# A change to a kernel

A Trainium2 kernel in raw Bass. Each change is traced through the code before it is run; then its result is given, and at the end why.

## The inputs

From the reference program:

~~~python
D_MODEL = 1024
BATCH = 1
SEQ = 256
DEPTH = 1
HG_HEADS = 8
HG_DK = 128
HG_DV = D_MODEL // HG_HEADS
HG_CHUNK = 32
NSA_HEADS = 8
NSA_GROUPS = 2
NSA_REP = NSA_HEADS // NSA_GROUPS
NSA_DK = 128
NSA_DV = 128
CMP_BLOCK = 32
CMP_STRIDE = 16
CMP_HIDDEN = 128
SLC_BLOCK = 64
SLC_TOPK = 16
WINDOW = 512
Q_BLOCK = 64
FORCE_SCORE = 1e4
REL_BUCKETS = 32
REL_MAX_DIST = 128
N_GROUPS = 4
EXP_PER_GROUP = 8
N_EXPERTS = N_GROUPS * EXP_PER_GROUP
TOPK_IN_GROUP = 2
D_EXPERT = D_MODEL // 2
MOE_BLOCK = 128
ALPHA = (2 * DEPTH) ** 0.25
BETA = (8 * DEPTH) ** -0.25
SPLITS = (HG_HEADS * HG_DK, HG_HEADS * HG_DK, HG_HEADS * HG_DV, HG_HEADS * HG_DV,
          NSA_HEADS * NSA_DK,
          NSA_GROUPS * NSA_DK, NSA_GROUPS * NSA_DV,
          NSA_GROUPS * NSA_DK, NSA_GROUPS * NSA_DV,
          NSA_GROUPS * NSA_DK, NSA_GROUPS * NSA_DV,
          3 * NSA_HEADS, D_MODEL, D_MODEL)
D_IN = sum(SPLITS)
N_MEM = 256
HEAD_DIM = 64
ATT_HEADS = 4
CONV_WIDTH = 384
def setup_inputs(seed=0):
    out = dict(first_inputs(seed))
    for name, value in second_inputs(seed + 1).items():
        if name != "x":
            out[name + "_2"] = value
    return out
def setup_inputs(seed=0):
    import zlib
    import numpy as np
    out = dict(_drawn_inputs(seed))
    spreads = {}
    factors = {'b_in': 4.49,
     'hg_lb_logits': 2.859,
     'hg_norm_w': 3.356,
     'cmp_pos_k': 8.0,
     'cmp_w1_k': 3.097,
     'cmp_b1_k': 64.0,
     'cmp_pos_v': 7.038,
     'cmp_b1_v': 8.0,
     'router_grp_b': 8.0,
     'router_exp_b': 3.375,
     'norm_mem_g_2': 8.0,
     'conv_b_2': 25.287,
     'conv_ln_b_2': 51.697,
     'k_k_2': 43.848,
     'lnx_g_2': 13.402,
     'lnx_b_2': 64.0,
     'conv_ln_g_2': 8.0,
     'k_a_2': 2.706,
     'norm_ffn_g_2': 6.839,
     'r_k_2': 2.795}
    for name, (base, spread) in spreads.items():
        noise = np.random.default_rng([zlib.crc32(name.encode()), seed]).standard_normal(out[name].shape)
        drawn = base * np.exp(spread * noise) if base else spread * noise
        out[name] = __import__('jax').numpy.asarray(drawn.astype(out[name].dtype))
    for name, factor in factors.items():
        out[name] = (out[name] * factor).astype(out[name].dtype)
    return out
~~~

## The kernel

This version passes the check below. Parts that the changes do not touch are left out, as marked.

~~~python
from contextlib import ExitStack
import numpy as np
import concourse.bass as bass
from concourse import mybir
F32 = mybir.dt.float32
ALU = mybir.AluOpType
ACT = mybir.ActivationFunctionType
AX = mybir.AxisListType
P = 128
D = 1024
KC = D // P
T = 256
# ... lines 13 to 17 left out
BANKS = 8
# ... lines 19 to 28 left out
    cols, at = {}, 0
# ... lines 30 to 91 left out
def build(nc, A, out):
    with ExitStack() as ctx:
        def sb(name, n):
            return ctx.enter_context(nc.sbuf_tensor(name, [P, n], F32))
        sems = {}
        def S(name):
            if name not in sems:
                sems[name] = ctx.enter_context(nc.semaphore(name))
            return sems[name]
# ... lines 101 to 106 left out
        AR = sb("arena", 10 * 2048)
# ... lines 108 to 113 left out
        ps = ctx.enter_context(nc.psum_tensor("ps", [P, BANKS * 512], F32))
# ... lines 115 to 118 left out
        def arena(i, n=1):
            return AR[:, i * 2048:(i + n) * 2048]
# ... lines 121 to 130 left out
        plan, at = {}, 0
# ... lines 132 to 136 left out
        def bank(j, n=512, rows=P):
            return ps[0:rows, (j % BANKS) * 512:(j % BANKS) * 512 + n]
# ... lines 139 to 279 left out
                return p[:, 768 + NBLK * t:768 + NBLK * t + NBLK]
            o = 256 * t + (kind - 1) * n
            return p[:, o:o + n]
        def probT(h, i):
            o = (h % 2) * 1024 + i * 128
            return arena(1)[:, o:o + 128]
        def jU(h, t):
            return J("head", t if h == 0 else 2 + 3 * (h - 1) + t)
        def jO(h):
            return J("head", 3 * h + 4 if h < HEADS - 1 else 3 * h + 2)
        nsa = [("scores", 0, i) for i in range(3)]
        for h in range(HEADS):
            if h + 1 < HEADS:
                nsa += [("scores", h + 1, i) for i in range(3)]
            if h + 2 < HEADS:
                nsa.append(("gate", h + 2, 0))
            nsa += [("ada", i, 0) for i in ADA_BEFORE[h]]
            nsa += [("out", h, i) for i in range(2)]
            nsa += [("ada", i, 0) for i in ADA_WITHIN[h]]
            nsa.append(("out", h, 2))
        def jS(h, i):
            return J("nsa", nsa.index(("scores", h, i)))
        def jG(i):
            return J("mg0", i) if i < 2 else J("nsa", nsa.index(("gate", i, 0)))
        def jT(h, i):
            return J("nsa", nsa.index(("out", h, i)))
        def jA(i):
            return J("nsa", nsa.index(("ada", i, 0)))
        ones_row = ident[0:1, 0:1].to_broadcast([1, P])
        logitT = arena(4)[0:36, 0:256]
        scoreT = arena(7)[0:NE2, 1024:1280]
        def small(o, n):
            return v3(rt[:, 512 + o:512 + o + TT * n], TT)
        lg, oh4, el2, oh1, oh2, comb = (small(o, n) for o, n in ((0, 36), (72, 4), (80, 32), (144, 32), (208, 32), (272, 32)))
        rt_exp = small(336, 4)
        gmax, gkm, m1, m2, rt_d = (rt[:, 856 + 2 * i:858 + 2 * i] for i in range(5))
        combT = arena(4)[0:NE1, 0:256]
        chosen, ones1, place = (arena(9)[0:NE1, 256 * i:256 * i + 256] for i in range(3))
# ... lines 318 to 324 stand in the diff
            eng.wait_ge(S("spread_ready"), 1)
            return eng.value_load(compact[0:1, 0:1], min_val=0, max_val=1)
        def all_out_heads(eng):
            for h in range(HEADS):
                is_out(eng, jO(h))
        memn, memT = v3(arena(3), TT), v3(arena(7), KC)
        xn2 = v3(arena(6), TT)
        kmT, vm = v3(vv[:, 0:512], 2), v3(vv[:, 512:1024], 2)
        qa = v3(AR[:, 17280:17792], 2)
        def c3(o, n=256):
            return v3(AR[:, o:o + 3 * n], 3)
        PR = v3(AR[:, 8448:11544], 12)
        CA, CS = c3(16512), c3(13232)
        wide = ((N2 - 1) % RING) * TILE + 2048
        CU = ring[:, wide:wide + 3 * 288].rearrange("p (a b) -> p a b", a=3)
        PF = v3(AR[:, 0:3072], 12)
        R_, K_, V_ = PF[:, 0:3], PF[:, 3:6], PF[:, 6:9]
        KKn, GG, BON, YY = c3(3072), c3(5376), c3(6144), c3(6912)
        MIX = hT
        CV = MIX[:, 2:5, :]
        SG = [c3(3840), ring[:, wide + 1242:wide + 2010].rearrange("p (a b) -> p a b", a=3)]
        AA = [c3(4608), PF[:, 9:12]]
        KKs = c3(17792)
        TMc = AR[:, 18560:18816]
        VTOK = v3(AR[:, 7680:8448], TT)
        late4, late5 = ((N2 - 1 + k) % RING * TILE for k in (2, 3))
        lags = ring[:, late4:late4 + 12 * 284].rearrange("p (g n) -> p g n", g=12)
        tapc = AR[:, 20352:20448]
        taps = [v3(a, n) for a, n in ((AR[:, 11904:13184], 40), (ring[:, wide - 1920:wide - 128], 56))]
        front = [AR[:, 8448:11136], ring[:, late5:late5 + 2688]]
        KKIN, PIN, KIN, PEND, KEND = ([v3(f[:, o:o + 384], 3) for f in front] for o in (0, 1152, 1536, 1920, 2304))
        RIN = [[v3(f[:, 384 + 384 * i:768 + 384 * i], 3) for i in range(2)] for f in front]
        BI, BP, CUM = PEND, KEND, PIN
        RHS = [v3(AR[:, 11136:11904], HEADS6), v3(ring[:, late5 + 2688:late5 + 3456], HEADS6)]
        PTOK = [AR[:, 14208:14592], AR[:, 14592:14976]]
        KTOK = [AR[:, 14976:15360], AR[:, 15360:15744]]
        WU = [v3(ring[:, late4 + 768 * d:late4 + 768 * d + 768], HEADS6) for d in range(2)]
        GB = [v3(ring[:, late4 + 1536 + 768 * d:late4 + 2304 + 768 * d], NC4) for d in range(2)]
# ... lines 363 to 381 left out
        def dbanks(d):
            return ps[:, 2048 * d:2048 * d + 2048].rearrange("p (b n) -> p b n", b=4)
        def dbank(d, b, o, n):
            return ps[:, 2048 * d + 512 * b + o:2048 * d + 512 * b + o + n]
# ... lines 386 to 394 left out
        HT2 = arena(4)[:, 0:512]
# ... lines 396 to 414 left out
        def _(sp):
# ... lines 416 to 475 left out
            def tile2(e, m, at):
                name, half = (("w_e_gate_2", 0), ("w_e_up_2", 0), ("w_e_gate_2", 1), ("w_e_up_2", 1),
                              ("w_e_down_2", 0), ("w_e_down_2", 1))[m]
                src = pxk(A[name][e])[:, 4 * half:4 * half + 4, :]
                if name == "w_e_down_2":
                    src = pxk(A[name][e][half * 512:(half + 1) * 512, :])
# ... lines 482 to 504 left out
        def _(pool):
# ... lines 506 to 534 left out
            def rsqrt(dst, src):
                asked[0] += 1
                pool.wait_ge(S("variance_ready"), asked[0])
                half = C("mhalf").to_broadcast([P, src.shape[1]])
                nc.gpsimd.tensor_tensor(dst, src, half, ALU.pow).then_inc(S("rstd_ready"), 1)
# ... lines 540 to 573 left out
            def gather1(turn, at):
                late = not isinstance(turn, int)
                cols = bass.ds(turn * CAP1 + CAP1 * at, CAP1) if late else slice(CAP1 * at, CAP1 * at + CAP1)
# ... lines 577 to 662 left out
        def _(act):
# ... lines 664 to 672 left out
            def parts(j, dst, i):
                is_full(act, j)
                frees(nc.scalar.copy(dst[:, i // 2, (i % 2) * 512:(i % 2) * 512 + 512], bank(j)), j)
# ... lines 676 to 683 left out
            for i, r in enumerate(VROWS):
                is_full(act, J("cols", i))
                frees(nc.scalar.copy(colv[:, i * 128:i * 128 + r], bank(J("cols", i), r)), J("cols", i))
            all_out(act, "cols", 4)
            is_full(act, J("rel"))
            frees(nc.scalar.copy(relsb, bank(J("rel"), rows=HEADS)), J("rel"))
# ... lines 690 to 722 left out
            for i in range(2):
# ... lines 724 to 726 left out
                frees(nc.scalar.copy(hpart[:, i, :], bank(J("part", i), P)), J("part", i))
# ... lines 728 to 732 left out
            frees(nc.scalar.copy(kcmp, bank(J("kcmp"), 30)), J("kcmp"))
            is_full(act, J("vcmp"))
            frees(nc.scalar.copy(vcmp, v3(bank(J("vcmp"), 256, NBLK), 2)), J("vcmp"))
            for j in range(4):
# ... lines 737 to 739 left out
                for t in range(TT):
                    ins = nc.scalar.copy(KT[:, t, 2 * j * P:(2 * j + 2) * P].rearrange("p (h n) -> p h n", h=2),
                                         v4(bank(J("KT", j)), 2, 2)[:, :, t, :])
                frees(ins, J("KT", j))
            for h in range(HEADS):
# ... lines 745 to 749 left out
                ins = nc.scalar.copy(O[:, :, h, :], v3(bank(jO(h), 256), TT))
# ... lines 751 to 770 left out
            def carry(h):
                j = jT(h, 0)
                is_full(act, j)
                nc.scalar.copy(arena(1)[:, (h % 2) * 1024:(h % 2) * 1024 + 256], bank(j, 256))
                frees(nc.scalar.copy(arena(1)[0:NBLK, (h % 2) * 1024 + 256:(h % 2) * 1024 + 512],
                                     ps[0:NBLK, (j % BANKS) * 512 + 256:(j % BANKS) * 512 + 512]), j)
                j = jT(h, 1)
                is_full(act, j)
                frees(nc.scalar.copy(arena(1)[:, (h % 2) * 1024 + 512:(h % 2) * 1024 + 1024], bank(j)), j)
                j = jT(h, 2)
                is_full(act, j)
                frees(nc.scalar.copy(ONT[:, h, :], bank(j, 256)), j)
# ... lines 783 to 797 left out
            for t in range(TT):
                is_full(act, J("vm", t))
                frees(nc.scalar.copy(vm[:, t, :], bank(J("vm", t), 256)), J("vm", t))
# ... lines 801 to 804 left out
                is_full(act, J("h2T", j))
                for i in range(2):
                    k = 2 * j + i
                    ins = nc.scalar.activation(hT[:, k, :], v3(bank(J("h2T", j)), 2)[:, i, :], ACT.Identity,
                                               bias=modc2[:, k:k + 1], scale=modc2[:, 8 + k:9 + k])
                frees(ins, J("h2T", j))
            is_full(act, J("logitT"))
            frees(nc.scalar.copy(logitT, bank(J("logitT"), T, 36)), J("logitT"))
            act.wait_ge(S("route_max"), 1)
            nc.scalar.activation(rt_exp, rt_exp, ACT.Exp).then_inc(S("route_exp"), 1)
            act.wait_ge(S("route_top"), 1)
            nc.scalar.activation(rt_d, rt_d, ACT.Exp).then_inc(S("route_exp"), 1)
            is_full(act, J("combT"))
            frees(nc.scalar.copy(combT, bank(J("combT"), T, NE1)), J("combT"))
            is_full(act, J("km"))
            frees(nc.scalar.copy(kmT, v3(bank(J("km")), 2)), J("km"))
            def silus(turn, at):
                for f in range(4):
                    act.wait_ge(S("up_full"), turn * 4 + (4 * at + f + 1))
                    if not isinstance(turn, int) or at > 0:
                        act.wait_ge(S("hid_ready"), turn * 4 + (4 * (at - 1) + f + 1))
                    nc.scalar.activation(silu[:, f, :], ps[:, f * 512:f * 512 + 256], ACT.Silu)\
                        .then_inc(S("silu_ready"), 1)
            fits = is_compact(act)
            with act.If(fits > 0):
                for b in range(BANKS):
                    act.sem_inc(free[b], 2)
                def gathered(g):
                    act.wait_ge(S("comb1_full"), g)
                    for k in range(4):
                        ins = nc.scalar.activation(XE1[:, k, :], ps[:, 1024 + 128 * k:1152 + 128 * k], ACT.Identity,
                                                   bias=modc2[:, k:k + 1], scale=modc2[:, 8 + k:9 + k])
                    ins.then_inc(S("xe1_ready"), 1)
                def expert(turn, at):
                    m = at % 2
                    act.wait_ge(S("sum1_ready"), turn + (at + 1))
                    nc.scalar.activation(sg1, sum1[0:32], ACT.Silu).then_inc(S("silu1_ready"), 1)
# ... lines 842 to 848 stand in the diff
                with act.Fori(0, NE1 // 4 - 1) as i:
                    gathered(i + 2)
                    for at in range(4):
                        expert(i * 4, 3 + at)
                expert(0, NE1 - 1)
            with act.If(fits < 1):
                for i in range(16):
                    is_full(act, J("comb", i))
                    frees(nc.scalar.copy(WB[:, 2 * i:2 * i + 2, :], v3(bank(J("comb", i)), 2)), J("comb", i))
                silus(0, 0)
                with act.Fori(0, NE1 - 1) as i:
                    silus(i, 1)
            for j in (0, 2):
                is_full(act, J("h3T", j))
                for i in range(2):
                    ins = nc.scalar.activation(hT[:, 2 * j + i, :], v3(bank(J("h3T", j)), 2)[:, i, :], ACT.Copy,
                                               scale=col(0, VA["nmix"] + 2 * j + i))
                frees(ins, J("h3T", j))
            act.wait_ge(S("pads_ready"), 1)
            for j in range(6):
                is_full(act, J("in2", j))
                frees(nc.scalar.copy(PR[:, 2 * j:2 * j + 2, 1:257], v3(bank(J("in2", j)), 2)), J("in2", j))
            act.wait_ge(S("shifted"), 1)
            nc.scalar.activation(PF[:, 9, :], PF[:, 9, :], ACT.Tanh).then_inc(S("tanh_ready"), 1)
            nc.scalar.activation(PF[:, 11, :], PF[:, 11, :], ACT.Sigmoid).then_inc(S("tanh_ready"), 1)
            b = [v3(bank(J("in2b", j)), 2) for j in range(2)]
            is_full(act, J("in2b", 0))
            nc.scalar.copy(CA[:, 2, :], b[0][:, 0, :])
            frees(nc.scalar.activation(CS[:, 0, :], b[0][:, 1, :], ACT.Sigmoid), J("in2b", 0))
            is_full(act, J("in2b", 1))
            frees(nc.scalar.activation(CS[:, 1:3, :], b[1], ACT.Sigmoid), J("in2b", 1))
            def low_rank(name, dst, func, stack_col):
                for i in range(2):
                    j = J(name, i)
                    is_full(act, j)
                    for c in range(2 * i, min(3, 2 * i + 2)):
                        o = bank(j)[:, (c % 2) * 256:(c % 2) * 256 + 256]
                        if func is None:
                            ins = nc.scalar.copy(dst[:, c, :], o)
# ... lines 888 to 909 left out
            for t in range(TT):
                is_full(act, J("vt", t))
                frees(nc.scalar.copy(VTOK[:, t, :], bank(J("vt", t), 384)), J("vt", t))
# ... lines 913 to 915 left out
            frees(nc.scalar.copy(CA[:, 0:2, :], v3(bank(J("ca")), 2)), J("ca"))
            is_full(act, J("qa"))
            frees(nc.scalar.copy(qa, v3(bank(J("qa")), 2)), J("qa"))
# ... lines 919 to 925 left out
            def mcarry(h):
                is_full(act, jM(f"T{h}"))
                frees(nc.scalar.copy(mprobT(h), v3(bank(jM(f"T{h}")), TT)), jM(f"T{h}"))
            def mout(i):
                is_full(act, jM(f"O{i}"))
                frees(nc.scalar.copy(MIX[:, i, :], bank(jM(f"O{i}"), 256)), jM(f"O{i}"))
# ... lines 932 to 950 left out
            for p, pair in enumerate(PAIRS):
                for d, t in pair:
                    act.wait_ge(S("tok_full"), 6 * p + 3 * d + 1)
                    nc.scalar.copy(RHS[d][:, :, 0:64], v3(dbank(d, 2, 0, 384), 6)).then_inc(S("tok_out"), 1)
                    for i, (b, dst) in enumerate(((3, PTOK), (0, KTOK))):
                        act.wait_ge(S("tok_full"), 6 * p + 3 * d + i + 2)
                        nc.scalar.copy(dst[d], dbank(d, b, 0, 384)).then_inc(S("tok_out"), 1)
                for d, t in pair:
                    act.wait_ge(S("rhs_full"), 6 * p + d + 1)
                    nc.scalar.copy(RHS[d][:, :, 64:128], v3(dbank(d, 0, 0, 384), 6)).then_inc(S("solve_out"), 1)
                for lev in range(4):
                    for d, t in pair:
                        act.wait_ge(S("lev_full"), 16 * p + 4 * lev + 2 + d + 1)
                        nc.scalar.copy(X[d], dbank(d, 3, 192, 192)).then_inc(S("x_out"), 1)
# ... lines 965 to 972 left out
                for s in range(NC4):
                    n = NC4 * p + s
                    for d, t in pair:
# ... lines 976 to 978 left out
                        nc.scalar.copy(HS[d][(n + 1) % 2], v3(dbank(d, chunk_at(d, s), 192, 192), 3))\
# ... lines 980 to 999 left out
            frees(nc.scalar.copy(scoreT, bank(J("scoreT"), T, NE2)), J("scoreT"))
# ... lines 1001 to 1003 left out
            frees(nc.scalar.copy(work, bank(J("affT"), T, NE2)), J("affT"))
            act.wait_ge(S("router_bias_loaded"), 48)
            with act.Fori(0, NE2 // 4) as i:
                act.wait_ge(S("xe_full"), i + 1)
                for k in range(4):
                    ins = nc.scalar.activation(XE[:, k, :], ps[:, 1024 + 128 * k:1152 + 128 * k], ACT.Copy,
                                               scale=nffn8[:, k:k + 1])
                ins.then_inc(S("xe_ready"), 1)
                for j in range(4):
                    act.wait_ge(S("up2_tiles"), i * 8 + (2 * j + 2 + UP0))
                    nc.scalar.activation(sg2, ps[0:64, (j % 2) * 512:(j % 2) * 512 + 512], ACT.Silu)\
                        .then_inc(S("silu2_ready"), 1)
                    act.wait_ge(S("turned2"), i * 4 + (j + 2))
                    nc.scalar.copy(HT2, ps[:, (j % 2) * 512:(j % 2) * 512 + 512]).then_inc(S("hidT_ready"), 1)
                    act.wait_ge(S("down2_tiles"), i * 8 + (2 * j + 2))
                    nc.scalar.copy(YE[:, 0:512], ps[:, 1024:1536]).then_inc(S("ye0_ready"), 1)
        @block.tensor
        def _(pe):
# ... lines 1022 to 1042 left out
            def mm(o, lhsT, rhs, start=True, stop=True):
                return nc.tensor.matmul(o, lhsT, rhs, start=start, stop=stop)
            def chunk_pair(name, i, wt, c0, src):
                products(job(name, i), wt, c0, src)
            def products(j, wt, c0, src, turned=None):
                for c in range(2):
                    for k in range(KC):
                        if turned and c == 0 and k % 2 == 0:
                            is_out(pe, J(turned, k // 2))
                        ins = mm(bank(j)[:, c * 256:c * 256 + 256], wt[:, k, c0 + c * P:c0 + (c + 1) * P],
                                 src[:, k, :], k == 0, k == KC - 1)
                fills(ins, j)
            def token_half(name, i, wt, c0, n, src, t, bias=None, o=None, j=None):
                j = job(name, i) if j is None else j
                o = bank(j, n) if o is None else o
                if bias is not None:
                    mm(o, ones_row, bias, True, False)
                for k in range(KC):
                    ins = mm(o, src[:, k, t * P:(t + 1) * P], wt[:, k, c0:c0 + n], bias is None and k == 0, k == KC - 1)
# ... lines 1062 to 1084 left out
            def modulation(j, i, c, first, last):
                n = tile("ada")
                for k in range(KC):
                    q = k % 4
                    ins = mm(bank(j)[32 * q:32 * q + 32, :], c[:, k, 7 - i:39 - i], slot(n, (8, 512))[:, k, :],
                             first and k < 4, last and k >= 4)
                return ins
            def mod_rows(name, i0):
                for i in range(2):
                    j = job(name, i)
                    fills(mm(bank(j), C("fold")[:, i0 + i:i0 + i + 1].to_broadcast([P, P]), mod2), j)
# ... lines 1096 to 1104 left out
            for k in range(4):
                ins = mm(bank(j)[:, 4 * k:4 * k + 4], mod1[:, k * P:(k + 1) * P], C("fold")[:, 0:4])
# ... lines 1107 to 1113 left out
            fills(mm(bank(j, rows=HEADS), rel, onehot), j)
# ... lines 1115 to 1145 left out
            for i in range(2):
# ... lines 1147 to 1149 left out
                for p in range(32):
                    q = p % 4
                    ins = mm(bank(j, P)[32 * q:32 * q + 32, :], blocks[i][:, 30 * p:30 * p + 32],
                             slot(n, (32, 128))[:, p, :], p < 4, p >= 28)
                fills(ins, j)
            for i in range(2):
                is_out(pe, J("part", i))
                j = job("hid", i)
                fills(mm(bank(j, 30), hpart[:, i, :], C("fold")), j)
# ... lines 1159 to 1161 left out
            fills(mm(bank(j, 30), slot(n, (2, 128))[:, 0, :], h1[:, 0, :]), j)
            is_out(pe, J("hid", 1))
            j = job("vcmp")
            for g in range(2):
                ins = mm(bank(j, rows=NBLK)[:, g * P:(g + 1) * P], h1[:, 1, g * NBLK:(g + 1) * NBLK],
# ... lines 1167 to 1176 left out
            for jj in range(4):
                j = job("att", jj)
                for c in range(2):
                    for t in range(TT):
                        h = 2 * jj + c
                        ins = mm(v4(bank(j), 2, 2)[:, c, t, :], KI[:, h, t * P:(t + 1) * P], Q[:, h, t * P:(t + 1) * P])
                fills(ins, j)
            def updates(h):
# ... lines 1185 to 1187 left out
                for t in range(TT):
                    j = start(jU(h, t))
                    fills(mm(bank(j), KT[:, t, h * P:(h + 1) * P], VM[:, h % 2, t].rearrange("p c v -> p (c v)")), j)
            def outputs(h):
# ... lines 1192 to 1194 left out
                for t in range(TT):
                    o = v3(bank(j, 256), TT)[:, t, :]
                    first = 1 if t == 0 else 0
                    nc.tensor.matmul(o, AT[:, 2 * h + t, :], V[:, t, h * P:(h + 1) * P], start=True, stop=True,
                                     skip_group_check=True)
                    for c in range(first, NC4):
                        a = t * P + c * CHUNK
                        ins = nc.tensor.matmul(o[c * CHUNK:(c + 1) * CHUNK, :], Q[:, h, a:a + CHUNK],
                                               SH[:, h % 2, NC4 * t + c, :], start=False, stop=True,
                                               skip_group_check=True)
# ... lines 1205 to 1215 left out
            def scores(h):
                g = h // 4
                j = start(jS(h, 0))
                for t in range(TT):
                    ins = mm(bank(j)[:, NBLK * t:NBLK * t + NBLK], NQ[:, h, t * P:(t + 1) * P],
                             kcmp[:, g * NBLK:(g + 1) * NBLK])
                fills(ins, j)
                for t in range(TT):
                    j = start(jS(h, 1 + t))
                    n = P * (t + 1)
                    for i, k in enumerate((ks, kw)):
                        ins = mm(bank(j)[:, i * n:(i + 1) * n], NQ[:, h, t * P:(t + 1) * P], k[:, g, 0:n])
# ... lines 1228 to 1232 left out
            def weigh(h):
# ... lines 1234 to 1255 left out
                for t in range(TT):
                    for i, (a, b) in enumerate(parts[t]):
                        ins = mm(bank(j)[:, t * P:(t + 1) * P], a, b, i == 0, i == len(parts[t]) - 1)
# ... lines 1259 to 1293 left out
            def logits(name, turned, wt, n, per=2):
                j = job(name)
                for k in range(KC):
                    if k % per == 0:
                        is_out(pe, J(turned, k // per))
                    ins = mm(bank(j, T, n), wt[:, k, :], hT[:, k, :], k == 0, k == KC - 1)
# ... lines 1300 to 1309 left out
            for k in range(KC):
                for half in range(2):
                    ins = mm(bank(j)[64 * half:64 * half + 64, 2 * k:2 * k + 2], mod2[:, k::KC], C("fold")[:, 2 + half:6:2])
# ... lines 1313 to 1337 left out
            for b in range(4, 8):
                nc.tensor.matmul(ps[:, b * 512:b * 512 + 512], zeros[:, 0:P], zeros, start=True,
                                 stop=True, skip_group_check=True)
# ... lines 1341 to 1345 left out
            with pe.If(fits < 1):
                for i in range(16):
                    j = job("comb", i)
                    for k in range(2):
                        e = 2 * i + k
                        ins = mm(bank(j)[:, k * 256:k * 256 + 256], ident[0:NE1, e:e + 1].to_broadcast([NE1, P]), combT)
                    fills(ins, j)
                for b in range(4, 8):
                    is_out(pe, max(J("comb", i) for i in range(16) if J("comb", i) % BANKS == b))
                    nc.tensor.matmul(ps[:, b * 512:b * 512 + 512], zeros[:, 0:P], zeros, start=True,
                                     stop=True, skip_group_check=True)
# ... lines 1357 to 1359 left out
            def up(turn, at, pos):
# ... lines 1361 to 1365 left out
                for f in range(4):
                    if late or at > 0:
                        pe.wait_ge(S("hid_ready"), turn * 4 + (4 * (at - 1) + f + 1))
                    for half, wt in enumerate((a, b)):
                        for k in range(KC):
                            ins = mm(ps[:, f * 512 + half * 256:f * 512 + half * 256 + 256],
                                     wt[:, k, f::4], hT[:, k, :], k == 0, k == KC - 1)
                    ins.then_inc(S("up_full"), 1)
            def down(turn, at, pos):
                wt = slot(N1 + pos, (4, 1024))
                n = N1 + pos
                late = not isinstance(turn, int)
                pe.wait_ge(loaded[n % RING], (turn * 8 if late else 0) + load_count(n))
                for f in range(4):
                    pe.wait_ge(S("hid_ready"), turn * 4 + (4 * at + f + 1))
                    for t in range(TT):
                        for half in range(2):
                            b = 4 + 2 * t + half
                            ins = nc.tensor.matmul(ps[:, b * 512:b * 512 + 512],
                                                   hid[:, at % 2, f, t * P:(t + 1) * P],
                                                   wt[:, f, half * 512:half * 512 + 512], start=False, stop=True,
                                                   skip_group_check=True)
                ins.then_inc(S("down_done"), 1)
            def arrived1(turn, pos):
                n = N1 + pos
                pe.wait_ge(loaded[n % RING], (0 if isinstance(turn, int) else turn * 8) + load_count(n))
            def up_compact(turn, at, pos):
                wt = []
                for m in range(2):
                    arrived1(turn, pos + m)
                    wt.append(slot(N1 + pos + m, (8, 512)))
                for k in range(4):
                    for q in range(4):
                        kk = 4 * (q // 2) + k
                        ins = mm(ps[32 * q:32 * q + 32, (at % 2) * 512:(at % 2) * 512 + 512], XE1[:, kk, 32 * (at % 4):32 * (at % 4) + 32],
                                 wt[q % 2][:, kk, :], k == 0, k == 3)
                ins.then_inc(S("up_full"), 4)
            def down_compact(turn, at, pos):
                u = ps[:, (at % 2) * 512:(at % 2) * 512 + 512]
                pe.wait_ge(S("gate1_ready"), turn + (at + 1))
                pe.wait_ge(S("hid1_ready"), turn + (at + 1))
                for t in range(TT):
                    nc.tensor.transpose(u[:, 256 + t * P:256 + (t + 1) * P], gateR[:, t].rearrange("p a n -> p (a n)"),
                                        ident)
                for c in range(4):
                    ins = nc.tensor.transpose(u[:, 32 * c:32 * c + 32], hid1[:, c::4], ident[0:32, 0:32])
                ins.then_inc(S("turned1"), 1)
# ... lines 1413 to 1431 stand in the diff
                for k in range(KC):
                    for t in range(TT):
                        ins = mm(ps[:, 1024 + 128 * k:1152 + 128 * k], h2[:, t, k::KC], onep1[:, t, cols], t == 0,
                                 t == TT - 1)
                ins.then_inc(S("comb1_full"), 1)
            def compact_experts():
                gather(0)
                pe.wait_ge(S("xe1_ready"), 2)
                up_compact(0, 0, 0)
                up_compact(0, 1, 2)
                down_compact(0, 0, 4)
                for m in range(2):
                    up_compact(0, 2 + m, 5 + 3 * m)
                    down_compact(0, 1 + m, 7 + 3 * m)
                pe.wait_ge(S("spread_ready"), 2)
                with pe.Fori(0, NE1 // 4 - 1) as i:
                    gather(i + 1)
                    pe.wait_ge(S("xe1_ready"), i * 2 + 4)
                    for m in range(4):
                        up_compact(i * 4, 4 + m, 11 + 3 * m)
                        down_compact(i * 4, 3 + m, 13 + 3 * m)
                down_compact(0, NE1 - 1, 3 * NE1 - 1)
            def all_experts():
                up(0, 0, 0)
                up(0, 1, 2)
                down(0, 0, 4)
                with pe.Fori(0, (NE1 - 2) // 2) as i:
                    for m in range(2):
                        up(i * 2, 2 + m, 5 + 3 * m)
                        down(i * 2, 1 + m, 7 + 3 * m)
                down(0, NE1 - 1, 3 * NE1 - 1)
            with pe.If(fits > 0):
                compact_experts()
            with pe.If(fits < 1):
                all_experts()
            wpos[0] = R2
            half_transposes("h3T", xn2, "mix_normed", 4)
            for i in range(3):
# ... lines 1470 to 1480 left out
            for name, m, rows, src in (("w0", 0, slice(0, 64), 9), ("w1", 0, slice(64, 128), 9), ("gg", 2, slice(0, P), 11),
                                       ("a0", 1, slice(0, 64), 10), ("a1", 1, slice(64, 128), 10)):
                for i in range(2):
                    j = job(name, i)
                    for c in range(2 * i, min(3, 2 * i + 2)):
                        ins = mm(bank(j)[:, (c % 2) * 256:(c % 2) * 256 + 256], up2[rows, m, c * P:(c + 1) * P],
# ... lines 1487 to 1489 left out
            def block_sums(name, src):
                for i in range(2):
                    j = job(name, i)
                    for c in range(2 * i, min(3, 2 * i + 2)):
                        ins = mm(bank(j)[:, (c % 2) * 256:(c % 2) * 256 + 256], msk("bone"), src[:, c, :])
# ... lines 1495 to 1511 left out
            def mscore(h):
                j = start(jM(f"S{h}"))
                r = slice(64 * (h % 2), 64 * (h % 2) + 64)
                for t in range(TT):
                    ins = mm(v3(bank(j), TT)[:, t, :], qa[r, h // 2, t * P:(t + 1) * P], kmT[r, h // 2, :])
# ... lines 1517 to 1524 left out
            def mweigh(i):
# ... lines 1526 to 1528 left out
                for h in (2 * i, 2 * i + 1):
                    for m in range(TT):
                        ins = mm(bank(j, 256)[64 * (h % 2):64 * (h % 2) + 64, :], vm[:, m, 64 * h:64 * h + 64],
                                 mprobT(h)[:, m, :], m == 0, m == TT - 1)
                fills(ins, j)
            def conv(c):
# ... lines 1535 to 1538 left out
                for s in range(8):
                    for q in range(4):
                        g = 4 * c + q
                        ins = mm(bank(j)[32 * q:32 * q + 32, (c % 2) * 256:(c % 2) * 256 + 256], taps[g > 4][:, 8 * g + s - (40 if g > 4 else 0), :],
# ... lines 1543 to 1546 left out
            def channel_sums(name, src):
                j = start(jM(name))
                for c in range(3):
                    ins = mm(bank(j, 256), ones_square, src[:, c, :], c == 0, c == 2)
# ... lines 1551 to 1567 left out
            def product(o, lhsT, rhs, start=True):
                return nc.tensor.matmul(o, lhsT, rhs, start=start, stop=True, skip_group_check=True)
# ... lines 1570 to 1580 left out
            def pair_products(p, d, i):
# ... lines 1582 to 1589 left out
                for pc in range(3):
                    for c in range(NC4):
                        tc = slice(32 * c, 32 * c + 32)
                        for par in range(2):
                            r = slice(64 * par, 64 * par + 64)
# ... lines 1595 to 1598 left out
            def bonus(p, d, t):
                pe.wait_ge(S("prod_out"), 8 * p + 2 + 2 * d + 2)
                for h in range(HEADS6):
                    for c in range(NC4):
                        tc = slice(32 * c, 32 * c + 32)
# ... lines 1604 to 1623 left out
            def solved(p, d):
# ... lines 1625 to 1627 left out
                for i in range(2):
                    for h in range(3 * i, 3 * i + 3):
                        for c in range(NC4):
                            tc = slice(32 * c, 32 * c + 32)
# ... lines 1632 to 1636 left out
            def reads(p, d):
                pe.wait_ge(S("solve_out"), 6 * p + 2 + 2 * d + 2)
                for h in range(HEADS6):
                    for c in range(NC4):
                        tc = slice(32 * c, 32 * c + 32)
                        ins = product(lane(d, c, h, 192, 32), WU[d][tc, h, 0:64], block32(PR_[d], c, unit(h)))
                ins.then_inc(S("qg_full"), 1)
            def decayed(p, d):
                pe.wait_ge(S("rg_out"), 4 * p + d + 1)
                for h in range(HEADS6):
                    for c in range(NC4):
                        tc = slice(32 * c, 32 * c + 32)
                        ins = product(lane(d, c, h, 0, 64), WU[d][tc, h, 0:64], PTOK[d][tc, 64 * h:64 * h + 64])
                ins.then_inc(S("qg_full"), 1)
            def additions(p, d, t):
                pe.wait_ge(S("rg_out"), 4 * p + 2 + d + 1)
                for i in range(2):
                    for h in range(HEADS6):
                        for c in range(NC4):
                            tc, hc = slice(32 * c, 32 * c + 32), slice(64 * h, 64 * h + 64)
                            a, b = (PTOK[d][tc, hc], WU[d][tc, h, 64:128]) if i == 0 else                                 (KTOK[d][tc, hc], VTOK[tc, t, hc])
                            ins = product(lane(d, c, h, 192, 64), a, b, i == 0 and h < 2)
                for i in range(2):
                    for h in range(HEADS6):
                        for c in range(NC4):
                            tc, hc = slice(32 * c, 32 * c + 32), slice(64 * h, 64 * h + 64)
# ... lines 1663 to 1666 left out
            def advance(p, d, s):
# ... lines 1668 to 1672 left out
                for h in range(HEADS6):
                    r, pc = slice(64 * (h % 2), 64 * (h % 2) + 64), h // 2
# ... lines 1675 to 1677 left out
                if n < 2 * NC4 - 1:
                    for h in range(HEADS6):
                        r, pc = slice(64 * (h % 2), 64 * (h % 2) + 64), h // 2
# ... lines 1681 to 1712 left out
            def project(k0, k1):
                for n, js in outs:
                    for t, j in enumerate(js):
                        for k in range(k0, k1):
                            ins = mm(bank(j), MIX[:, k, t * P:(t + 1) * P], slot(n, (8, 512))[:, k, :], k == 0, k == 7)
# ... lines 1718 to 1725 left out
            for t in range(TT):
                for n, js in outs:
                    for k in range(5, KC):
                        ins = mm(bank(js[t]), MIX[:, k, t * P:(t + 1) * P], slot(n, (8, 512))[:, k, :], False, k == 7)
# ... lines 1730 to 1748 left out
            for b in range(4, 8):
                nc.tensor.matmul(ps[:, b * 512:b * 512 + 512], zrow[:, 0:P], zrow, start=True, stop=True,
                                 skip_group_check=True)
# ... lines 1752 to 1761 left out
            with pe.Fori(0, NE2 // 4) as i:
                for k in range(KC):
                    for t in range(TT):
                        ins = mm(ps[:, 1024 + 128 * k:1152 + 128 * k], xf[:, t, k::KC],
                                 onep[:, t, bass.ds(i * 128, 128)], t == 0, t == TT - 1)
                ins.then_inc(S("xe_full"), 1)
                for m in range(4):
                    if m == 0:
                        pe.wait_ge(S("xe_ready"), i * 2 + 2)
                    u = ps[:, (m % 2) * 512:(m % 2) * 512 + 512]
                    for half in range(2):
                        wt = []
                        for g in range(2):
                            n = N2 + 6 * m + 2 * half + g
                            pe.wait_ge(loaded[n % RING], i * 64 + load_count(n))
                            wt.append(slot(n, (4, 1024)))
                        for k in range(4):
                            for q in range(4):
                                ins = mm(u[32 * q:32 * q + 32, :], XE[:, 4 * half + k, 32 * m:32 * m + 32],
                                         wt[q // 2][:, k, (q % 2) * 512:(q % 2) * 512 + 512],
                                         half == 0 and k == 0, half == 1 and k == 3)
# ... lines 1783 to 1792 left out
                    for part in range(2):
                        n = N2 + 6 * m + 4 + part
                        pe.wait_ge(loaded[n % RING], i * 64 + load_count(n))
                        for half in range(2):
                            for q in range(4):
                                ins = mm(ps[32 * q:32 * q + 32, 1024 + 512 * half:1536 + 512 * half],
                                         HT2[:, 64 * q + 32 * part:64 * q + 32 * part + 32],
                                         slot(n, (4, 1024))[:, q, half * 512:half * 512 + 512], part == 0, part == 1)
# ... lines 1801 to 1803 left out
                    for t in range(TT):
                        for half in range(2):
                            b = 4 + 2 * t + half
                            ins = nc.tensor.matmul(ps[:, b * 512:b * 512 + 512], HT2[:, 256 + t * P:256 + (t + 1) * P],
                                                   YE[:, half * 512:half * 512 + 512], start=False, stop=True,
                                                   skip_group_check=True)
            nc.tensor.matmul(ps[0:1, 0:1], ident[0:1, 0:1], ident[0:1, 0:1], start=True, stop=True)\
                .then_inc(S("comb2_done"), 1)
        @block.vector
        def _(dve):
# ... lines 1814 to 1827 left out
            cp = nc.vector.tensor_copy
# ... lines 1829 to 1857 left out
            def mod_columns(j, dst, shift, scale):
                is_full(dve, j)
                cp(dst[0], shift)
# ... lines 1861 to 1864 left out
            def sliding(dst, name):
                link(nc.vector.memset(dst, 0.0))
                say(cp(dst[:, :, 7], ccol[:, 0:8]), name)
# ... lines 1868 to 1927 left out
            cp(dec, L[:, :, CHUNK - 1::CHUNK])
# ... lines 1929 to 1937 left out
            for h in range(HEADS):
# ... lines 1939 to 1941 left out
                for t in range(TT):
                    j = jU(h, t)
                    is_full(dve, j)
                    for c in range(NC4):
                        n = NC4 * t + c
                        u = v3(bank(j), NC4)[:, c, :]
                        if n == 0:
                            link(cp(s[:, 1, :], u))
# ... lines 1950 to 2042 left out
            def residual(j, gate, t, half, src):
                c = slice(half * 512, half * 512 + 512)
# ... lines 2045 to 2102 left out
            ts(compact[0:1, 0:1], most, float(CAP1), None, ALU.is_le)
            carried(ts(rank1, v3(bank(j, 64), TT), -1.0, float(NE1), ALU.mult, ALU.add), j)
            for t in range(TT):
                ins = tt(v3(onep1[:, t, 0:P], 4), last(rank1[:, t, 0:4], CAP1), mid(C("ekey"), 4), ALU.is_equal)
            say(ins, "spread_ready")
            for t in range(TT):
                ins = tt(v3(onep1[:, t, P:], NE1 - 4), last(rank1[:, t, 4:], CAP1), mid(C("ekey"), NE1 - 4),
                         ALU.is_equal)
            link(ins)
            for t in range(TT):
                ins = tt(v3(gatep1[:, t, :], NE1), v3(onep1[:, t, :], NE1), last(comb[:, t, :], CAP1), ALU.mult)
            say(ins, "spread_ready")
            fits = dve.value_load(compact[0:1, 0:1], min_val=0, max_val=1)
            all_out(dve, "comb", 16)
            def hidden(turn, at):
                late = not isinstance(turn, int)
                wb = WB[:, turn + at, :]
                for f in range(4):
                    dve.wait_ge(S("silu_ready"), turn * 4 + (4 * at + f + 1))
                    if f == 0 and (late or at > 1):
                        dve.wait_ge(S("down_done"), turn + (at - 1))
                    tt(hid[:, at % 2, f, :], silu[:, f, :], wb, ALU.mult).then_inc(S("hid_step"), 1)
                    dve.wait_ge(S("hid_step"), turn * 4 + (4 * at + f + 1))
                    tt(hid[:, at % 2, f, :], hid[:, at % 2, f, :], ps[:, f * 512 + 256:f * 512 + 512], ALU.mult)\
                        .then_inc(S("hid_ready"), 1)
            with dve.If(fits > 0):
                def gathered(g):
                    dve.wait_ge(S("comb1_full"), g)
                    for k in range(4, 8):
                        ins = ts(XE1[:, k, :], ps[:, 1024 + 128 * k:1152 + 128 * k], modc2[:, 8 + k:9 + k],
                                 modc2[:, k:k + 1], ALU.mult, ALU.add)
                    ins.then_inc(S("xe1_ready"), 1)
                def expert(turn, at):
                    u = ps[:, (at % 2) * 512:(at % 2) * 512 + 512]
                    dve.wait_ge(S("up_full"), turn * 4 + 4 * (at + 1))
                    cp(part1, u[64:128]).then_inc(S("part_ready"), 1)
                    dve.wait_ge(S("part_ready"), turn + (at + 1))
                    tt(sum1, u[0:64], part1, ALU.add).then_inc(S("sum1_ready"), 1)
# ... lines 2141 to 2147 stand in the diff
                with dve.Fori(0, NE1 // 4 - 1) as i:
                    gathered(i + 2)
                    for at in range(4):
                        expert(i * 4, 3 + at)
                expert(0, NE1 - 1)
            with dve.If(fits < 1):
                hidden(0, 0)
                hidden(0, 1)
                with dve.Fori(0, (NE1 - 2) // 2) as i:
                    hidden(i * 2, 2)
                    hidden(i * 2, 3)
            dve.wait_ge(S("down_done"), NE1)
            for t in range(TT):
                for half in range(2):
                    b = 4 + 2 * t + half
                    residual(None, 3, t, half, ps[:, b * 512:b * 512 + 512])
            dve.wait_ge(S("ln2_loaded"), 32)
            affine_norm(x, lnr2[:, 0, :], lnr2[:, 1, :], "x2_ready")
            def scaled(name, stack_col):
                for j in (1, 3):
                    is_full(dve, J(name, j))
                    for i in range(2):
                        k = 2 * j + i
                        ins = ts(hT[:, k, :], v3(bank(J(name, j)), 2)[:, i, :], col(0, stack_col + k), None, ALU.mult)
                    frees(ins, J(name, j))
            rms_norm(xn2, x, "mix_normed")
            scaled("h3T", VA["nmix"])
            nc.vector.memset(PR[:, :, 0:1], 0.0)
            nc.vector.memset(PR[:, :, 257:258], 0.0).then_inc(S("pads_ready"), 1)
            link(tt(shift0, colv[:, 128:140], colv[:, 140:152], ALU.add))
            link(ts(shift0, shift0, -1.0, 1.0, ALU.mult, ALU.add))
            def mem_scores(h):
                j = jM(f"S{h}")
                is_full(dve, j)
                m = mmax[:, 2 * h:2 * h + 2]
                link(nc.vector.tensor_reduce(m, v3(bank(j), TT), AX.X, ALU.max, negate=True))
                say(ts(m, m, 0.125, None, ALU.mult), "mem_scores")
# ... lines 2185 to 2220 left out
            def prepare(p, d, part):
                t = dict(PAIRS[p])[d]
                tk = slice(t * P, (t + 1) * P)
                sg = SG[d][:, :, tk]
                if part == 0:
# ... lines 2226 to 2234 left out
                    link(cp(decc[d], bi[:, :, CHUNK - 1::CHUNK]))
# ... lines 2236 to 2292 left out
            for p, pair in enumerate(PAIRS):
                for d, t in pair:
                    dve.wait_ge(S("prod_full"), 4 * p + d + 1)
                    masked(ATM, d, slice(1, 3), 0, "strictT").then_inc(S("prod_out"), 1)
                for d, t in pair:
                    dve.wait_ge(S("prod_full"), 4 * p + 2 + d + 1)
                    masked(BT, d, slice(0, 4, 3), 0, "strictT").then_inc(S("prod_out"), 1)
                    masked(KR, d, slice(0, 4, 3), 96, "uptoT").then_inc(S("prod_out"), 1)
# ... lines 2301 to 2303 left out
                for d, t in pair:
                    masked(PR_, d, slice(1, 3), 96, "uptoT").then_inc(S("prod_out"), 1)
# ... lines 2306 to 2335 left out
                for d, t in pair:
# ... lines 2337 to 2340 left out
                    if p == 0:
                        ins = cp(y, in_banks(d, 384))
# ... lines 2343 to 2362 left out
            def second_residual(t):
                for i in range(2):
                    j = J("y2", 2 * i + t)
                    is_full(dve, j)
                    c = slice(512 * i, 512 * i + 512)
# ... lines 2368 to 2375 left out
            carried(cp(aff, v3(bank(j, 32), TT)), j)
# ... lines 2377 to 2393 left out
            carried(cp(rank, v3(bank(j, 32), TT)), j)
# ... lines 2395 to 2401 left out
            with dve.Fori(0, NE2 // 4) as i:
                dve.wait_ge(S("xe_full"), i + 1)
                tt(XE[:, 4:8, :], v3(ps[:, 1536:2048], 4), last(nffn8[:, 4:8], P), ALU.mult).then_inc(S("xe_ready"), 1)
                for j in range(4):
                    dve.wait_ge(S("silu2_ready"), i * 4 + (j + 1))
                    tt(hid2, sg2, ps[64:128, (j % 2) * 512:(j % 2) * 512 + 512], ALU.mult).then_inc(S("hid2_ready"), 1)
                    dve.wait_ge(S("down2_tiles"), i * 8 + (2 * j + 2))
                    cp(YE[:, 512:1024], ps[:, 1536:2048]).then_inc(S("ye1_ready"), 1)
            dve.wait_ge(S("comb2_done"), 1)
            for t in range(TT):
                for half in range(2):
                    b = 4 + 2 * t + half
                    c = slice(half * 512, half * 512 + 512)
                    ins = tt(x[:, t, c], x[:, t, c], ps[:, b * 512:b * 512 + 512], ALU.add)
# ... lines 2416 to 2448 left out
~~~

## The check

Each version is built for the chip and then run in the instruction-level simulator with its race detector on. The run must end, and the outputs must be finite and agree with the reference within bounds. A version can fail by a data race, a semaphore race, a deadlock, NaN or inf, wrong values, a read of memory that it has not written, or a refusal by the build. The simulator fills memory that was never written with NaN and refuses most reads of bytes that still belong to an earlier tile. The race detector takes semaphore waits and drains, with what follows from them, as order. Queue order serves between TensorE's matmuls and transposes, except in the row-tile case below; on another engine it does not order a compute instruction's write after an earlier compute instruction's read, whatever the distance. It also counts as data races, when nothing orders them, two engines on one PSUM bank and 32-partition quadrant, reads included; two matmuls from different row tiles of one tiling mode into one bank and quadrant; and two Pool instructions in which different Q7 cores both read or both write the same 16 partitions, the cores being counted from each operand's start partition. A wait on an engine's compute instruction covers its earlier compute instructions. Most reads of SBUF or PSUM bytes last written under another tensor's name are refused, padding included.

## Change 1, to the kernel above

~~~diff
--- before.py
+++ after.py
@@ -318,7 +318,7 @@
         rank1, most = v3(rt[:, 872:936], TT), rt[0:1, 936:937]
         onep1, gatep1 = v3(arena(7), TT), v3(arena(9), TT)
         XE1 = v3(arena(0)[:, 0:1024], KC)
-        YE1 = arena(1)[:, 0:1024]
+        YE1 = arena(1)[:, 0:512]
         part1, sum1 = arena(1)[0:64, 1024:1536], arena(1)[0:64, 1536:2048]
         sg1, hid1 = arena(6)[0:CAP1, 0:512], arena(6)[0:CAP1, 512:1024]
         def is_compact(eng):
@@ -842,7 +842,7 @@
                     act.wait_ge(S("turned1"), turn + (at + 1))
                     nc.scalar.copy(HT2, ps[:, m * 512:m * 512 + 512]).then_inc(S("hidT1_ready"), 1)
                     act.wait_ge(S("down1_full"), turn + (at + 1))
-                    nc.scalar.copy(YE1[:, 0:512], ps[:, 1024:1536]).then_inc(S("ye10_ready"), 1)
+                    nc.scalar.copy(YE1[:, 0:256], ps[:, 1024:1280]).then_inc(S("ye10_ready"), 1)
                 gathered(1)
                 for at in range(3):
                     expert(0, at)
@@ -1413,19 +1413,20 @@
                 pe.wait_ge(S("hidT1_ready"), turn + (at + 1))
                 arrived1(turn, pos)
                 wt = slot(N1 + pos, (4, 1024))
-                for half in range(2):
-                    for q in range(4):
-                        ins = mm(ps[32 * q:32 * q + 32, 1024 + 512 * half:1536 + 512 * half],
-                                 HT2[:, 32 * q:32 * q + 32], wt[:, q, half * 512:half * 512 + 512])
+                for i in range(2):
+                    for half in range(2):
+                        for two in range(2):
+                            q, f = 2 * half + two, 2 * two + i
+                            ins = mm(ps[32 * q:32 * q + 32, 1024:1536], HT2[:, 32 * f:32 * f + 32],
+                                     wt[:, f, half * 512:half * 512 + 512], i == 0, i == 1)
                 ins.then_inc(S("down1_full"), 1)
                 pe.wait_ge(S("ye10_ready"), turn + (at + 1))
                 pe.wait_ge(S("ye11_ready"), turn + (at + 1))
                 for t in range(TT):
                     for half in range(2):
-                        b = 4 + 2 * t + half
-                        ins = nc.tensor.matmul(ps[:, b * 512:b * 512 + 512], HT2[:, 256 + t * P:256 + (t + 1) * P],
-                                               YE1[:, half * 512:half * 512 + 512], start=False, stop=True,
-                                               skip_group_check=True)
+                        b, r = 4 + 2 * t + half, slice(64 * half, 64 * half + 64)
+                        ins = nc.tensor.matmul(ps[:, b * 512:b * 512 + 512], HT2[r, 256 + t * P:256 + (t + 1) * P],
+                                               YE1[r, :], start=False, stop=True, skip_group_check=True)
                 ins.then_inc(S("down_done"), 1)
             def gather(g):
                 cols = slice(0, P) if isinstance(g, int) else bass.ds(g * P, P)
@@ -2141,7 +2142,7 @@
                     dve.wait_ge(S("silu1_ready"), turn + (at + 1))
                     tt(hid1, sg1, sum1[32:64], ALU.mult).then_inc(S("hid1_ready"), 1)
                     dve.wait_ge(S("down1_full"), turn + (at + 1))
-                    cp(YE1[:, 512:1024], ps[:, 1536:2048]).then_inc(S("ye11_ready"), 1)
+                    cp(YE1[:, 256:512], ps[:, 1280:1536]).then_inc(S("ye11_ready"), 1)
                 gathered(1)
                 for at in range(3):
                     expert(0, at)
~~~

### Trace

1. The diff, hunk by hunk.
 - `YE1 = arena(1)[:, 0:512]`: the SBUF view shrinks from 1024 to 512 columns.
 - Scalar, in `expert`: the copy becomes `YE1[:, 0:256]` from `ps[:, 1024:1280]`; semaphores `down1_full` and `ye10_ready` are kept.
 - Tensor, in `down_compact`: eight down products go into `ps[32q:32q+32, 1024:1536]`, two accumulating per quadrant. The combine uses 64-row slices `HT2[r, ...]` and `YE1[r, :]` into banks 4 to 7.
 - Vector, in `expert`: the copy becomes `YE1[:, 256:512]` from `ps[:, 1280:1536]`; `down1_full` and `ye11_ready` are kept.

2. `YE1` space and names. The view lies inside the old one, in the arena tensor, and ends at column 512, below `part1` at 1024. Scalar writes 0:256 and Vector writes 256:512, so all 512 columns of all 128 partitions are written before `YE1[r, :]` is read, because the tensor engine waits on `ye10_ready` and `ye11_ready` at `turn + (at + 1)`. No unwritten byte is read.

3. Down products, run by hand.
 - i=0: half 0, two 0 gives q=0, f=0; two 1 gives q=1, f=2. Half 1 gives q=2, f=0 and q=3, f=2. All have start true.
 - i=1: q=0, f=1; q=1, f=3; q=2, f=1; q=3, f=3. All have stop true.
 - So quadrants 0 and 1 hold output columns 0:512 for f in {0,1} and {2,3}; quadrants 2 and 3 hold columns 512:1024 for the same sets.
 The question is whether the four interleaved starts in bank 2 erase each other's accumulate bits. The Trainium skill's PSUM page says a first matmul clears bits only in the bank times the quadrants it writes, and that groups in different quadrants of one bank are independent. Each q is its own quadrant, so i=1 adds onto i=0 correctly.

4. Operands of those products. The stationary slice is `HT2[:, 32*f:32*f+32]`, 128 rows by 32 columns, and the output starts at partition 32q. The moving operand `wt[:, f, half*512:half*512+512]` has 512 columns, which is one bank. Every f and half is covered exactly once, eight products as before. All of them use the full 128 rows, so they differ only in column tile, not row tile.

5. Combine values. The transposed gate block `HT2[:, 256 + t*P : ...]` comes from `gateR[:, t]` flattened as `p a n`. The old combine multiplied all 128 rows against four partial sums, one per quadrant, so the gate rows repeat every 32 partitions. For half 0, r = 0:64 meets the two partial sums of columns 0:512; for half 1, r = 64:128 meets those of columns 512:1024. Summed over the two quadrants each gives f 0 to 3. The values come out as before.

6. Combine row tiles. The suspicion is that two row tiles now share a bank. t=0, half 0: rows 0:64, bank 4. t=0, half 1: rows 64:128, bank 5. t=1: rows 0:64 to bank 6, rows 64:128 to bank 7. On expert 1, a middle expert such as 16 and the last, 31, the mapping repeats, so each bank is always fed by one 64-row tile. Both operands of each product begin at the same partition, 0 or 64, which is a legal position. No row-tile clash arises here.

7. Counts and reuse. Per expert, `down1_full`, `ye10_ready`, `ye11_ready` and `down_done` still rise by one each; for at=0 the waits want 1, for the last 32. The next expert's `YE1` copies wait for the next `down1_full`, attached to a product after the combine in the tensor queue, where matmuls complete in order; `YE1` reuse is ordered. The next down products into bank 2 follow the waits on both ready semaphores, so tensor writes do not meet the copies.

8. The two evacuations, by bank. A bank holds 512 fp32 columns, so 1024:1536 is bank 2. Scalar:
 `act.wait_ge(S("down1_full"), turn + (at + 1))`, then `copy(YE1[:, 0:256], ps[:, 1024:1280])`.
 Vector:
 `dve.wait_ge(S("down1_full"), turn + (at + 1))`, then `cp(YE1[:, 256:512], ps[:, 1280:1536])`.
 Before, Vector read 1536:2048, bank 3, while Scalar read bank 2. Now both read bank 2 over all 128 partitions, columns 0:256 and 256:512 of it. Does anything order one read after the other?

9. Ordering sought for at=0. Scalar's earlier waits are `sum1_ready` and `turned1`; Vector's are `up_full`, `part_ready` and `silu1_ready`. All concern steps before `down1_full` reaches 1. After it, Scalar's copy raises `ye10_ready` and Vector's raises `ye11_ready`, and the printed waits on both are on the tensor engine. Neither copy precedes the other by any semaphore. With at=1 and later experts the same pair recurs. The same holds for `expert(i * 4, 3 + at)` and the final `expert(0, NE1 - 1)`.

10. Disjoint columns do not help: the PSUM page reports ScalarE-read with VectorE-read on one bank and quadrant raising a collision even at disjoint columns, and the check counts two engines on one bank and quadrant, reads included. The gather path, by contrast, keeps Scalar on `1024 + 128*k` for k<4 (bank 2) and Vector on k 4 to 7 (bank 3).

11. Weighing. Build legality, accumulation, values and counts hold on the printed lines. The unordered pair of bank 2 reads occurs at the first expert of the compact branch, on every schedule in the sense that nothing orders it. The only escape is that the branch `fits > 0` is not taken, since the routing load is not computed here; the rewritten branch is the one evidently meant to run. The forecast is a PSUM bank conflict between Scalar and Vector, reported as a data race.

Verdict before the run: it fails with a data race (chance of passing: 4 in 100).

### Result

The version failed with a data race.

~~~text
PsumBankConflict: PSUM bank conflict (core 0): Activation READ(ps) and the earlier DVE READ(ps) both use PSUM bank 2, partitions 0-31, and nothing orders them: the earlier instruction is DVE instruction #369 and engine Activation is only synchronized with DVE instructions through #368.
Prior Instruction I-7291 : DVE TensorCopy wait:S[down1_full]>=1 out=[dt.float32@arena_set+2304:[[20480, 128], [1, 256]]] in=[dt.float32@ps_set+1280:[[4096, 128], [1, 256]]]  update:S[ye11_ready]++1
Current Instruction I-1115 : ACT TensorCopy wait:S[down1_full]>=1 out=[dt.float32@arena_set+2048:[[20480, 128], [1, 256]]] in=[dt.float32@ps_set+1024:[[4096, 128], [1, 256]]]  update:S[ye10_ready]++1
~~~

## Trying a fix

Steps 8 and 9 found it: the message's Activation read at `ps` 1024 and DVE read at 1280 share bank 2, both behind `down1_full` >= 1. One copy must wait for the other; Vector waiting on `ye10_ready` keeps the one-bank layout and both engines.

~~~diff
--- before.py
+++ after.py
@@ -2143,4 +2143,5 @@
                     tt(hid1, sg1, sum1[32:64], ALU.mult).then_inc(S("hid1_ready"), 1)
                     dve.wait_ge(S("down1_full"), turn + (at + 1))
+                    dve.wait_ge(S("ye10_ready"), turn + (at + 1))
                     cp(YE1[:, 256:512], ps[:, 1280:1536]).then_inc(S("ye11_ready"), 1)
                 gathered(1)
~~~

Scalar's copy raises `ye10_ready` on completion, so Vector's read follows it. The count is 1 at the first expert and 32 at the last. Scalar's next copy needs a later `down1_full`, which the tensor engine reaches only after `ye11_ready`, so the new wait races with no increment. Scalar's copy needs nothing from Vector after `hid1_ready`, so no cycle arises. The 64-row combine could still hide a fault, but its banks and operands look sound. Chance of passing: 91 in 100.

The patched version passed the check.

The pass confirms that ordering the two copies is enough, and that the eight-product layout and 64-row combine meet the check; the patched version was not run on a chip. The patch cures the fault and keeps the whole change, but gives up any overlap of the two bank 2 reads. Scalar could have waited on `ye11_ready` before its copy instead.

## Why change 1 failed

The rule, in the check's text and on the Trainium skill's PSUM page, is that two engines on one bank and 32-partition quadrant conflict when nothing orders them, reads included; the page adds disjoint columns. Before the change separate banks protected these lines: Vector read `1536:2048`, so two waits on one producer were enough. The fault is real on a chip whenever the reads overlap: the page measured ScalarE-read with VectorE-read raising `PSUM_COLLISION` and mostly returning wrong data.

The trace in hindsight. The forecast was right, and for the right cause. Steps 8 to 10 decided it, and they hold.

Step 5's repetition of the gate rows every 32 partitions was inferred from the old combine. Its conclusion, and step 6's on row tiles, are supported by the patched version, which keeps those products and passes the check. The result also settles step 11's doubt: the compact branch is taken.

To carry over. When a change packs a PSUM result into fewer banks, recompute the bank and the 32-partition quadrants of every evacuating read; waits of two engines on the same producer do not by themselves order the engines against each other, and disjoint columns of one bank and quadrant do not separate them.
